# A change to a kernel

A Trainium2 kernel in raw Bass. Each change is traced through the code before it is run; then its result is given, and at the end why.

## The inputs

From the reference program:

~~~python
D_MODEL = 1024
BATCH = 1
SEQ = 256
DEPTH = 2
CHUNK = 64
Q_BLOCK = 128
D_FF = 2816
C_CONV = 512
CONV_WIDTH = 31
N_HEADS = 8
NOPE_DIM = 64
ROPE_DIM = 32
QK_DIM = NOPE_DIM + ROPE_DIM
V_DIM = 64
Q_LORA = 256
KV_LORA = 256
ROPE_THETA = 10000.0
EPS = 1e-6
D_IN = 2 * C_CONV + Q_LORA + KV_LORA + ROPE_DIM + 2 * D_MODEL
kernel_name = 'hybrid_conformer_mla_gated'
_drawn_inputs = setup_inputs
def setup_inputs(seed: int = 0) -> dict:
    key = jax.random.key(seed)
    ks = jax.random.split(key, 32)
    def nrm(k, shape, fan_in):
        return jax.random.normal(k, shape, jnp.float32) * fan_in ** -0.5
    def gain(k, shape):
        return 1.0 + 0.05 * jax.random.normal(k, shape, jnp.float32)
    def small(k, shape, s):
        return s * jax.random.normal(k, shape, jnp.float32)
    x = jax.random.normal(ks[0], (BATCH, SEQ, D_MODEL), jnp.float32)
    offset = jax.random.randint(ks[1], (BATCH, 1), 0, 1024, dtype=jnp.int32)
    positions = offset + jnp.arange(SEQ, dtype=jnp.int32)[None, :]
    return {
        'x': x,
        'positions': positions,
        'ffn1_norm': gain(ks[2], (DEPTH, D_MODEL)),
        'ffn1_w_gate': nrm(ks[3], (DEPTH, D_MODEL, D_FF), D_MODEL),
        'ffn1_w_up': nrm(ks[4], (DEPTH, D_MODEL, D_FF), D_MODEL),
        'ffn1_w_down': nrm(ks[5], (DEPTH, D_FF, D_MODEL), D_FF),
        'mix_norm': gain(ks[6], (DEPTH, D_MODEL)),
        'w_in': nrm(ks[7], (DEPTH, D_MODEL, D_IN), D_MODEL),
        'gate_bias': small(ks[8], (DEPTH, 2, D_MODEL), 0.1),
        'conv_w': nrm(ks[9], (DEPTH, CONV_WIDTH, C_CONV), CONV_WIDTH),
        'conv_b': small(ks[10], (DEPTH, C_CONV), 0.02),
        'conv_ln_g': gain(ks[11], (DEPTH, C_CONV)),
        'conv_ln_b': small(ks[12], (DEPTH, C_CONV), 0.02),
        'w_conv_out': nrm(ks[13], (DEPTH, C_CONV, D_MODEL), C_CONV),
        'cq_norm': gain(ks[14], (DEPTH, Q_LORA)),
        'ckv_norm': gain(ks[15], (DEPTH, KV_LORA)),
        'w_uq': nrm(ks[16], (DEPTH, Q_LORA, N_HEADS * QK_DIM), Q_LORA),
        'w_ukv': nrm(ks[17], (DEPTH, KV_LORA, N_HEADS * (NOPE_DIM + V_DIM)), KV_LORA),
        'q_norm': gain(ks[18], (DEPTH, QK_DIM)),
        'k_norm': gain(ks[19], (DEPTH, QK_DIM)),
        'w_mla_out': nrm(ks[20], (DEPTH, N_HEADS * V_DIM, D_MODEL), N_HEADS * V_DIM),
        'w_out': nrm(ks[21], (DEPTH, D_MODEL, D_MODEL), D_MODEL),
        'ffn2_norm': gain(ks[22], (DEPTH, D_MODEL)),
        'ffn2_w_gate': nrm(ks[23], (DEPTH, D_MODEL, D_FF), D_MODEL),
        'ffn2_w_up': nrm(ks[24], (DEPTH, D_MODEL, D_FF), D_MODEL),
        'ffn2_w_down': nrm(ks[25], (DEPTH, D_FF, D_MODEL), D_FF),
    }
def setup_inputs(seed=0):
    import zlib
    import numpy as np
    out = dict(_drawn_inputs(seed))
    spreads = {}
    factors = {'gate_bias': 3.198,
     'conv_b': 2.993,
     'conv_ln_b': 6.404,
     'cq_norm': 8.0,
     'ckv_norm': 7.192,
     'q_norm': 8.0,
     'k_norm': 8.0}
    for name, (base, spread) in spreads.items():
        noise = np.random.default_rng([zlib.crc32(name.encode()), seed]).standard_normal(out[name].shape)
        drawn = base * np.exp(spread * noise) if base else spread * noise
        out[name] = __import__('jax').numpy.asarray(drawn.astype(out[name].dtype))
    for name, factor in factors.items():
        out[name] = (out[name] * factor).astype(out[name].dtype)
    return out
~~~

## The kernel

This version passes the check below. Parts that the changes do not touch are left out, as marked.

~~~python
from contextlib import ExitStack
import numpy as np
import concourse.bass as bass
from concourse import mybir
ALU = mybir.AluOpType
ACT = mybir.ActivationFunctionType
AX = mybir.AxisListType
F32 = mybir.dt.float32
F32R = mybir.dt.float32r
BF16 = mybir.dt.bfloat16
I32 = mybir.dt.int32
U16 = mybir.dt.uint16
P = 128
DEPTH = 2
D = 1024
SEQ = 256
TT = SEQ // P
KD = D // P
F = 2816
FC = 256
# ... lines 21 to 24 left out
H = 8
NOPE, ROPE, VD = 64, 32, 64
QK = NOPE + ROPE
# ... lines 28 to 36 left out
UNIT = 4 * PR
RAW = 3
RING = 6
# ... lines 40 to 86 left out
V_LG = V_CB + CT
V_LB = V_LG + CT
V_CQ = V_LB + CT
V_CKV = V_CQ + 2
V_QK = V_CKV + 2
# ... lines 92 to 112 left out
def trunk(nc, a):
    with ExitStack() as ctx:
        def sb(name, shape, dt=F32):
            return ctx.enter_context(nc.sbuf_tensor(name, shape, dt))
        def sem(name):
            return ctx.enter_context(nc.semaphore(name))
        raw = sb("raw", [P, RAW, UNIT])
        whi = sb("whi", [P, RING, UNIT], F32R)
        wlo = sb("wlo", [P, RING, UNIT], F32R)
        x = sb("x", [P, TT, D])
        hThi = sb("hThi", [P, KD, SEQ], F32R)
        hTlo = sb("hTlo", [P, KD, SEQ], F32R)
# ... lines 125 to 141 left out
        fgain = sb("fgain", [P, 2, DEPTH, KD])
# ... lines 143 to 178 left out
        sgate = gates[:, 0, 0:TT * FC].rearrange("p (t f) -> p t f", t=TT)
# ... lines 180 to 188 left out
        bank = ctx.enter_context(nc.psum_tensor("bank", [P, 8, 512], F32))
        raw_landed = [sem(f"raw_landed{i}") for i in range(RAW)]
        whi_ready = sem("whi_ready")
        wlo_ready = sem("wlo_ready")
        unit_free = sem("unit_free")
        small_landed = sem("small_landed")
        x_landed = [sem(f"x_landed{t}") for t in range(TT)]
        x_first = sem("x_first")
        x_second = sem("x_second")
        gain_landed = sem("gain_landed")
        fgain_landed = [sem(f"fgain_landed{f}") for f in range(2)]
# ... lines 200 to 205 stand in the diff
        last_new = sem("last_new")
        bias_landed = sem("bias_landed")
        vec_landed = sem("vec_landed")
        vec_used = sem("vec_used")
        const_ready = sem("const_ready")
        dve_const = sem("dve_const")
# ... lines 212 to 218 left out
        ntr = sem("ntr")
        nhi = sem("nhi")
        nlo = sem("nlo")
# ... lines 222 to 302 left out
        wg = (a["ffn1_w_gate"], a["ffn2_w_gate"])
        wu = (a["ffn1_w_up"], a["ffn2_w_up"])
# ... lines 305 to 308 left out
        def unit_released(eng, l, u):
            eng.wait_ge(unit_free, l * U_LAYER + u + (RING + 1))
# ... lines 311 to 335 left out
        def per_turned(l, n, t, h):
            if (l, n) == (0, 0):
                return h * TT + t + 1
            return 2 * TT + 2 * (l * 3 + n - 1) + h + 1
        def norm_bank(l, n, t, h):
            return 6 + (t if (l, n) == (0, 0) else h)
# ... lines 342 to 348 left out
        def slot(u, n):
            return u % n
        def view(t, u0, n, k):
            return t[:, slot(u0, RING), 0:n].rearrange("p (k n) -> p k n", k=k)
# ... lines 353 to 358 left out
        def _(sp):
            def summed(l, u):
# ... lines 361 to 364 left out
                if name == "B22":
                    sp.wait_ge(sum_ready["T2"], per_block(l, f, c))
                    sp.wait_ge(sum_ready["T3"], per_block(l, f, c))
                elif name == "B21":
                    sp.wait_ge(sum_ready["T4"], per_block(l, f, c))
            def place(l, u, pairs):
                r = load_index(l, u)
                if r >= RAW:
                    before = loaded_unit(r - RAW)
                    sp.wait_ge(wlo_ready, before + 1)
                    summed(before // U_LAYER, before % U_LAYER)
                for dst, src in pairs:
                    sp.dma_start(dst, src).then_inc(raw_landed[r % RAW], 16)
            def gate_up(l, f, c, h):
                u = unit_gu(f, c, h)
                dst = raw[:, raw_slot(l, u), 0:2048].rearrange("p (k g n) -> p k g n", k=4, g=2)
                rows = slice(4 * h * P, 4 * (h + 1) * P)
                cols = slice(c * FC, (c + 1) * FC)
# ... lines 383 to 387 left out
            def chain_load(l, f, c, i):
                b = per_block(l, f, c) - 1
                if b % len(BLK) == 0:
                    if i == 0:
                        sp.wait_ge(sq_ready, per_norm(l, 2 * f, 1))
                    elif l or f:
                        sp.wait_ge(block_joined[1], nth_norm(l, 2 * f, 0) + 1)
                else:
                    last = unit_block(f, BLK[b % len(BLK) - 1], "T3" if i else "T4")
                    sp.wait_ge(wlo_ready, l * U_LAYER + last + 1)
                dst = chain[i].rearrange("p (k n) -> p k n", k=4)
                src = quarter_of((wg, wu)[i][f], l, c, 0)
                for k in (0, 2):
                    sp.dma_start(dst[:, k:k + 2, :], src[:, k:k + 2, :]).then_inc(chain_landed[i], 16)
            def lower_load(l, f, c, name):
                u = unit_block(f, c, name)
                dst = raw[:, raw_slot(l, u), 0:2048].rearrange("p (k n) -> p k n", k=4)
                src = quarter_of((wg if name == "B21" else wu)[f], l, c, 1)
                place(l, u, [(dst[:, k:k + 2, :], src[:, k:k + 2, :]) for k in (0, 2)])
            def down(l, f, c):
                u = unit_down(f, c)
                dst = raw[:, raw_slot(l, u), 0:2048].rearrange("p (k n) -> p k n", k=2)
                place(l, u, [
                    (dst[:, k, :], wd[f][l, c * FC + k * P:c * FC + (k + 1) * P, :]) for k in range(2)])
            def load_gain(l):
                unit_released(sp, l, unit_block(0, BLK[-1], "T4"))
                sp.dma_start(gain[:, :], norms[1][bass.ds(l, 1), :].to_broadcast([P, D])).then_inc(gain_landed, 16)
            def plane_turn(l, f, c):
                sp.wait_ge(planes_ready, per_turn(l, f, c) * TT)
                sp.wait_ge(joined, per_turn(l, f, c))
                sp.dma_start_transpose(turned[:, :, :], planes.rearrange("p b k t f -> p (b k t f)")
                                       ).then_inc(turned_landed, 16)
            def block_turn(g, h):
                sp.wait_ge(block_planes[h], g + 1)
                sp.dma_start_transpose(block_turned[h][:, :, :], block_words[h].bitcast(U16)).then_inc(block_landed[h], 16)
            def norm_turn(l, n, t):
                for h in range(2):
                    block_turn(nth_norm(l, n, t), h)
# ... lines 426 to 431 stand in the diff
                rows = slice((4 * h + 2 * q) * P, (4 * h + 2 * q + 2) * P)
                if u >= RAW:
                    sp.wait_ge(wlo_ready, u - RAW + 1)
                for g, w in enumerate((wg[0], wu[0])):
                    sp.dma_start(dst[:, 2 * q:2 * q + 2, g, :],
                                 w[0, rows, c * FC:(c + 1) * FC].rearrange("(k p) n -> p k n", p=P)).then_inc(landed, 16)
            def ffn(l, f):
                def first():
                    if l == 0 and f == 0:
# ... lines 441 to 447 stand in the diff
                            first_quarter(u, 0, first_landed[u])
                            first_quarter(u, 1, raw_landed[slot(u, RAW)])
                        for t in range(TT):
                            sp.dma_start(posi[:, t:t + 1], a["positions"][0, t * P:(t + 1) * P].unsqueeze(1)
                                         ).then_inc(small_landed, 16)
                    else:
                        gate_up(l, f, 0, 0)
# ... lines 455 to 460 left out
                first()
# ... lines 462 to 507 left out
            def block_of(l, u, w, r0, k, c0, n):
                dst = raw[:, raw_slot(l, u), 0:k * n].rearrange("p (k n) -> p k n", k=k)
# ... lines 510 to 513 left out
            for l in range(DEPTH):
# ... lines 515 to 518 left out
                sp.wait_ge(vec_used, l + 1)
                sp.dma_start(vec[:, :], a["vec"][l]).then_inc(vec_landed, 16)
                for n, w in enumerate((a["q_norm"], a["k_norm"])):
                    sp.dma_start(qkg[:, n, :], w[bass.ds(l, 1), NOPE:QK].to_broadcast([P, ROPE])).then_inc(vec_landed, 16)
# ... lines 523 to 541 left out
            sp.wait_ge(x_new, 6 * DEPTH + 1)
            sp.dma_start(a["out"][0, 0:P, :], x[:, 0, :]).then_inc(stored, 16)
            for h in range(2):
                sp.wait_ge(last_new, h + 1)
                sp.dma_start(a["out"][0, P:SEQ, h * 512:(h + 1) * 512], x[:, 1, h * 512:(h + 1) * 512]).then_inc(stored, 16)
            sp.wait_ge(gain_landed, 16 * DEPTH)
            sp.wait_ge(stored, 16 * 3)
        @block.gpsimd
        def _(pool):
# ... lines 551 to 603 left out
            for l in range(DEPTH):
# ... lines 605 to 650 left out
                def split(u):
                    n = USED[u]
                    pool.wait_ge(whi_ready, l * U_LAYER + u + 1)
                    nc.gpsimd.tensor_tensor(wlo[:, slot(u, RING), 0:n], raw[:, raw_slot(l, u), 0:n],
                                            whi[:, slot(u, RING), 0:n].bitcast(F32),
                                            ALU.subtract).then_inc(wlo_ready, 1)
# ... lines 657 to 664 left out
        def _(pe):
# ... lines 666 to 670 left out
            def keep_busy(n):
                for _ in range(n):
                    nc.tensor.matmul(bank[:, 3, :], zero[:, 0:P], zero[:, :], start=True, stop=True)
# ... lines 674 to 684 left out
            def norm(l, n, t):
# ... lines 686 to 689 left out
                for h in range(2):
                    if t:
                        pe.wait_ge(nlo, per_norm_half(l, n, 0, h))
# ... lines 693 to 696 left out
                    ins.then_inc(ntr, 1)
            def ffn(l, f):
                n = 2 * f
                def gate_up(c, t, between=None):
# ... lines 701 to 709 left out
                    for h in range(2):
                        if c == 0:
                            pe.wait_ge(nlo, per_norm_half(l, n, t, h))
# ... lines 713 to 718 left out
                        if t == 1:
                            ins.then_inc(unit_free, 1)
# ... lines 721 to 724 left out
                def block_product(c, name, b, lhs, start=True, stop=True):
# ... lines 726 to 730 left out
                    ins.then_inc(unit_free, 1)
                def mixed_T(h, t):
                    def of(k):
                        cols = slice(t * P, (t + 1) * P)
# ... lines 735 to 762 left out
                    block_product(c, "T3", 4, mixed_T(0, 1), start=False)
                    pe.wait_ge(gu_ready, per_gu(l, f, at6, 1))
                    block_product(c, "T4", 7, plain_T(1, 1))
                    down(c - 1, 0)
                    down(c - 1, 1)
                def first_turn(t, h):
                    pe.wait_ge((x_first, x_second)[t] if h == 0 else x_landed[t], 16)
# ... lines 770 to 779 stand in the diff
                                                   view(right, h, 2048, 4)[:, k, :],
                                                   start=first and (h, k) == (0, 0), stop=last and (h, k) == (1, 3))
                        return ins
                    pe.wait_ge(nhi, per_norm_half(0, 0, t, h))
                    if q == 0:
                        pe.wait_ge(first_hi, h + 1)
                    else:
                        pe.wait_ge(whi_ready, h + 1)
                    term(hThi, whi, first=True)
# ... lines 789 to 796 stand in the diff
                        unit_waits(pe, 0, h)
                    ins = term(hThi, wlo, last=t == 0)
                    if t == 1:
# ... lines 800 to 810 stand in the diff
                                first_turn(1, 1)
                                turn_factors(1)
                            elif (h, q) == (1, 1):
                                ins.then_inc(gu_done, 1)
                            ins = first_products(1, h, q)
                        ins.then_inc(unit_free, 1)
                def second_gate_up(t):
                    for h in range(2):
                        for k in range(4):
                            if t == 0 and k == 0:
                                pe.wait_ge(first_lo, 3 + h)
                            elif t == 0 and k == 2:
                                unit_waits(pe, 0, 2 + h)
                            ins = products(gu_bank(1, t), hT(4 * h + k, t), wt(2 + h, 2048, 4, k, slice(0, 2 * FC)),
                                           start=(h == 0 and k == 0), stop=(h == 1 and k == 3))
                        if t == 1:
                            ins.then_inc(unit_free, 1)
# ... lines 828 to 835 left out
                def down(c, t, last=False, between=None):
# ... lines 837 to 842 left out
                    for k, m in order:
                        if between and (k, m) == (1, 0):
                            between()
                        ins = products(bank[:, 2 * t + m, :], gT((c % 2) * 2 + k, t),
                                       wt(unit_down(f, c), 2048, 2, k, slice(m * 512, (m + 1) * 512)),
                                       start=(c == 0 and k == 0),
                                       stop=last and k == 1, skip=True)
                        if final and (k, m) == (1, 0):
                            ins.then_inc(last_half, 1)
                    if t == 1:
                        ins.then_inc(unit_free, 1)
                    elif last:
                        ins.then_inc(acc_done, 1)
# ... lines 856 to 862 stand in the diff
                        pe.wait_ge(fgain_ready, 2)
                    else:
                        gate_up(0, 0, between=lambda: norm(l, n, 1))
                        gate_up(0, 1)
                        for t in range(TT):
                            gate_up(1, t)
                def pair(c):
# ... lines 870 to 881 left out
                first()
# ... lines 883 to 898 left out
            def conv_in(l, j, base, b0, between=None):
                for g in range(2):
# ... lines 901 to 909 left out
                    ins.then_inc(unit_free, 1)
# ... lines 911 to 947 left out
            def rows_out(l, u, units, lhs, t, b0, done, between={}):
                for i in range(units):
# ... lines 950 to 958 left out
                    if t == 1:
                        ins.then_inc(unit_free, 1)
# ... lines 961 to 977 left out
            def mixer(l):
# ... lines 979 to 996 left out
                for t in range(TT):
# ... lines 998 to 1005 left out
                    ins.then_inc(unit_free if t else q_done, 1)
                for t in range(TT):
# ... lines 1008 to 1016 left out
                    ins.then_inc(unit_free if t else kv_done, 1)
                pe.wait_ge(q_ready, (l + 1) * 4)
                conv_in(l, 1, M_C23, 0)
                for u8 in range(8):
# ... lines 1021 to 1027 left out
                    for t in range(TT):
# ... lines 1029 to 1042 left out
                        if t == 1:
                            ins.then_inc(unit_free, 1)
# ... lines 1045 to 1060 left out
                for t in range(TT):
                    pe.wait_ge(gate_sum, l * 8 + (6 if t == 0 else 8))
                    rows_out(l, UM + M_MLA, 2, gT, t, 2 - 2 * t, mla_done,
                             between={0: lambda: out_half(0), 1: lambda: out_half(1)} if t == 0 else
# ... lines 1065 to 1075 left out
                rows_out(l, UM + M_CO, 2, hT, 0, 4, co_done,
                         between={0: lambda: conv_half(0), 1: lambda: conv_half(1)})
# ... lines 1078 to 1082 left out
                rows_out(l, UM + M_WO, 4, hT, 1, 2, acc_done,
                         between={0: lambda: second_tile(0), 2: lambda: second_tile(1)})
            pe.sem_inc(unit_free, RING)
            pe.wait_ge(dve_const, 1)
            keep_busy(4)
            pe.wait_ge(const_ready, 4)
            turn_factors(0)
            keep_busy(1)
# ... lines 1091 to 1095 left out
        def _(act):
            def rounded(l, u, src):
                act.wait_ge(unit_free, l * U_LAYER + u + 1)
                nc.scalar.activation(whi[:, slot(u, RING), 0:USED[u]], src, ACT.Copy).then_inc(whi_ready, 1)
            def split(l, u):
                raw_waits(act, l, u)
                rounded(l, u, raw[:, raw_slot(l, u), 0:USED[u]])
# ... lines 1103 to 1108 left out
                                     accum_out=ss[:, t:t + 1]).then_inc(sq_ready, 1)
            def first_split(u, q):
                if q == 0:
                    act.wait_ge(first_landed[u], 32)
                else:
                    raw_waits(act, 0, u)
                act.wait_ge(unit_free, u + 1)
# ... lines 1116 to 1121 stand in the diff
                for k in range(4 * h, 4 * h + 4):
                    ins = nc.scalar.activation(hThi[:, k, t * P:(t + 1) * P],
                                               bank[:, norm_bank(l, n, t, h), (k - 4 * h) * P:(k - 4 * h + 1) * P],
                                               ACT.Copy,
                                               scale=fgain[:, n // 2, l, k:k + 1])
                ins.then_inc(nhi, 1)
            def load_factors(f):
                act.dma_start(gain_rows[f], norms[2 * f].rearrange("l (k p) -> (l k) p", p=P)).then_inc(fgain_landed[f], 16)
            def factors(f):
                act.wait_ge(fgain_turned, f + 1)
                nc.scalar.activation(fgain[:, f, :, :].rearrange("p l k -> p (l k)"), bank[:, f, 0:DEPTH * KD],
                                     ACT.Copy).then_inc(fgain_ready, 1)
            def ffn_rounds(l, n, t):
                for h in range(2):
                    gained_round(l, n, t, h)
            def block_split(g, h, words):
                nc.scalar.activation(block_words[h].bitcast(U16).rearrange("p (b k f) -> p b k f", b=2, k=4),
                                     words.bitcast(U16).rearrange("p (k f b) -> p b k f", k=4, b=2),
                                     ACT.Copy).then_inc(block_planes[h], 1)
            def block_round(g, h, t, ready):
                act.wait_ge(block_joined[h], g + 1)
                nc.scalar.activation(hThi[:, 4 * h:4 * h + 4, t * P:(t + 1) * P],
                                     block_out[h].rearrange("p (k n) -> p k n", k=4), ACT.Copy).then_inc(ready, 1)
# ... lines 1145 to 1148 left out
            def block_gained(l, n, t):
                for h in range(2):
                    act.wait_ge(block_joined[h], nth_norm(l, n, t) + 1)
                    for k in range(4):
                        ins = nc.scalar.activation(hThi[:, 4 * h + k, t * P:(t + 1) * P],
                                                   block_out[h][:, k * P:(k + 1) * P], ACT.Copy,
                                                   scale=fgain[:, n // 2, l, 4 * h + k:4 * h + k + 1])
                    ins.then_inc(nhi, 1)
            def norm_round(l, n, t):
                for h in range(2):
                    act.wait_ge(ntr, per_turned(l, n, t, h))
                    nc.scalar.activation(hThi[:, 4 * h:4 * h + 4, t * P:(t + 1) * P],
                                         bank[:, 6 + h, :].rearrange("p (k n) -> p k n", k=4),
                                         ACT.Copy).then_inc(nhi, 1)
            def ffn(l, f):
                def silu(c, t):
# ... lines 1165 to 1172 left out
                    nc.scalar.activation(sgate[:, t, :], gu_bank(c, t)[:, 0:FC], ACT.Silu,
                                         scale=rs[:, t:t + 1]).then_inc(silu_ready, 1)
                def keep(c, i, name):
# ... lines 1176 to 1185 left out
                    nc.scalar.activation(kept[(0, 2, 1, 3)[i]], bank[:, 5 if i == 1 else 4, :],
                                         ACT.Copy).then_inc(kept_ready, 1)
                def block_silu(c, t):
                    act.wait_ge((c11_ready, c21_ready)[t], per_block(l, f, c))
                    o = kept[3 * t]
                    nc.scalar.activation(o, o, ACT.Silu, scale=rs[:, t:t + 1]).then_inc(silu_ready, 2)
# ... lines 1192 to 1203 left out
                def mixed_round():
                    act.wait_ge(mix_step, (l * 2 + f + 1) * 5)
                    nc.scalar.activation(sThi[:, :, :], mixed, ACT.Copy).then_inc(mixed_hi, 1)
                def split_planes(c, t):
# ... lines 1208 to 1211 left out
                    nc.scalar.activation(planes[:, :, :, t, :], words, ACT.Copy).then_inc(planes_ready, 1)
                def round_joined(c):
# ... lines 1214 to 1216 left out
                    nc.scalar.activation(gThi[:, (c % 2) * 2:(c % 2) * 2 + 2, :], g_turned.rearrange("p (k n) -> p k n", k=2),
                                         ACT.Copy).then_inc(ghi, 2)
                def round_gu(c, t):
                    act.wait_ge(gtr, (l * 2 + f) * TT + t + 1)
                    nc.scalar.activation(gThi[:, (c % 2) * 2:(c % 2) * 2 + 2, t * P:(t + 1) * P],
                                         bank[:, 6 - 2 * t, 0:2 * P].rearrange("p (k n) -> p k n", k=2),
                                         ACT.Copy).then_inc(ghi, 1)
                def first():
# ... lines 1225 to 1351 left out
            def mixer(l):
# ... lines 1353 to 1378 left out
                for j in range(2):
                    act.wait_ge(lat_tr, l * 2 + j + 1)
                    for k in range(2):
                        nc.scalar.activation(gThi[:, 2 * j + k, :], bank[:, 6 + j, k * SEQ:(k + 1) * SEQ], ACT.Copy,
                                             scale=vec[:, V_CQ + 2 * j + k:V_CQ + 2 * j + k + 1]).then_inc(lat_hi, 1)
                one()
                unit_released(act, l, UM + M_C01 + 1)
                nc.scalar.activation(cacc[:, 0:2, :].rearrange("p c n -> p (c n)"), bank[:, 5, :], ACT.Tanh,
                                     scale=0.5).then_inc(tanh_ready, 1)
                one()
                for t in range(TT):
                    for b, c0, c1 in q_pieces(t):
# ... lines 1391 to 1394 left out
                        nc.scalar.activation(qtok[:, t, :, :].rearrange("p h d -> p (h d)")[:, c0:c1], b,
                                             ACT.Copy).then_inc(q_ready, 1)
# ... lines 1397 to 1399 left out
                for t in range(TT):
# ... lines 1401 to 1404 left out
                    for m in range(2):
                        kv = bank[:, 3 + 2 * t + m, :].rearrange("p (h d) -> p h d", h=4)
                        nc.scalar.activation(ktok[:, t, 4 * m:4 * m + 4, 0:NOPE], kv[:, :, 0:NOPE],
                                             ACT.Copy).then_inc(kv_ready, 1)
                        nc.scalar.activation(vtok[:, t, 4 * m:4 * m + 4, :], kv[:, :, NOPE:NOPE + VD],
                                             ACT.Copy).then_inc(kv_ready, 1)
                    act.wait_ge(pool_step, l * N_ROT + 7)
                    nc.scalar.activation(ktok[:, t, 1:H, NOPE:QK],
                                         ktok[:, t, 0:1, NOPE:QK].to_broadcast([P, H - 1, ROPE]),
                                         ACT.Copy).then_inc(kr_ready, 1)
# ... lines 1415 to 1426 left out
                nc.scalar.activation(cacc[:, 2:4, :].rearrange("p c n -> p (c n)"), bank[:, 1, :], ACT.Tanh,
                                     scale=0.5).then_inc(tanh_ready, 1)
                def head_copy(h):
                    act.wait_ge(qkt_done, l * H + h + 1)
                    for j in range(2):
                        nc.scalar.activation(qkT[0:QK, h % 2, j * SEQ:(j + 1) * SEQ],
                                             bank[0:QK, 4, j * SEQ:(j + 1) * SEQ], ACT.Copy,
                                             scale=vec[0:QK, V_QK + j:V_QK + j + 1]).then_inc(qkt_ready, 1)
# ... lines 1435 to 1440 left out
                def head_probs(h):
                    act.wait_ge(pt_done, l * H + h + 1)
                    nc.scalar.activation(pT[:, h % 2, :], bank[:, 4, 0:3 * P], ACT.Copy).then_inc(pt_ready, 1)
                def head_scale(h):
                    act.wait_ge(rsum_ready, l * H + h + 1)
                    nc.scalar.activation(prob[:, 0, 0:P], prob[:, 0, 0:P], ACT.Copy, scale=rsum[h % 2][:, 0:1])
                    nc.scalar.activation(prob[:, 1, :], prob[:, 1, :], ACT.Copy,
                                         scale=rsum[h % 2][:, 1:2]).then_inc(prob_ready, 1)
                def head_hi(h):
                    act.wait_ge(pv_done, l * H + h + 1)
                    rows = slice(h % 2 * VD, (h % 2 + 1) * VD)
                    nc.scalar.activation(gThi[rows, h // 2, :], bank[rows, 6, 0:SEQ], ACT.Copy).then_inc(ot_hi, 1)
                def gate_tanh(g):
                    for t in range(TT):
                        act.wait_ge(gate_sum, l * 8 + (g * 2 + t + 1))
                        o = gates[:, t, g * C:(g + 1) * C]
                        nc.scalar.activation(o, o, ACT.Tanh, scale=0.5).then_inc(gate_ready, 1)
# ... lines 1458 to 1486 left out
                for h in range(2):
                    for ct in (2 * h, 2 * h + 1):
                        nc.scalar.activation(cacc[:, ct, :], bank[:, 6 + h, (ct % 2) * SEQ:(ct % 2 + 1) * SEQ], ACT.Silu,
                                             scale=vec[:, V_LG + ct:V_LG + ct + 1],
                                             bias=vec[:, V_LB + ct:V_LB + ct + 1]).then_inc(act_silu, 1)
                    act.wait_ge(act_silu, l * CT + 2 * h + 2)
                    nc.scalar.activation(hThi[:, 2 * h:2 * h + 2, :], cacc[:, 2 * h:2 * h + 2, :],
                                         ACT.Copy).then_inc(c_hi, 1)
                one()
                one()
                for h in range(2):
                    act.wait_ge(yt_done, l * 2 + h + 1)
                    nc.scalar.activation(hThi[:, 4 * h:4 * h + 4, 0:P],
                                         bank[:, h, :].rearrange("p (k n) -> p k n", k=4), ACT.Copy).then_inc(yt_hi, 1)
# ... lines 1501 to 1507 left out
                assert next(s) == UB[1] + 2
            load_factors(0)
            act.wait_ge(const_ready, 2)
            nc.scalar.activation(small[:, 89:90], expo[:, :], ACT.Silu)
            load_factors(1)
            factors(0)
# ... lines 1514 to 1521 stand in the diff
                    block_gained(l, 0, 0)
                    ffn_rounds(l, 0, 1)
                ffn(l, 0)
                for h in range(2):
                    block_round(nth("mix", l), h, 0, nhi)
                norm_squares(l, 1, 1)
# ... lines 1528 to 1537 left out
        def _(dve):
            def remainder(l, u, src):
                dve.wait_ge(whi_ready, l * U_LAYER + u + 1)
                n = USED[u]
                nc.vector.tensor_tensor(wlo[:, slot(u, RING), 0:n], src, whi[:, slot(u, RING), 0:n].bitcast(F32),
                                        ALU.subtract).then_inc(wlo_ready, 1)
            def split(l, u):
                remainder(l, u, raw[:, raw_slot(l, u), 0:USED[u]])
            def rest(out, in_, hi):
                return nc.vector.tensor_tensor(out, in_, hi.bitcast(F32), ALU.subtract)
# ... lines 1548 to 1551 left out
            def block_rest(h, t):
                return rest(hTlo[:, 4 * h:4 * h + 4, t * P:(t + 1) * P], block_out[h].rearrange("p (k n) -> p k n", k=4),
# ... lines 1554 to 1558 left out
            def block_gained_rest(l, n, t):
                for h in range(2):
                    dve.wait_ge(nhi, per_norm_half(l, n, t, h))
                    for k in range(4):
                        o = hTlo[:, 4 * h + k, t * P:(t + 1) * P]
                        ins = nc.vector.scalar_tensor_tensor(out=o, in0=block_out[h][:, k * P:(k + 1) * P],
                                                             scalar=fgain[:, n // 2, l, 4 * h + k:4 * h + k + 1],
                                                             in1=hThi[:, 4 * h + k, t * P:(t + 1) * P].bitcast(F32),
                                                             op0=ALU.mult, op1=ALU.subtract)
                    ins.then_inc(nlo, 1)
            def norm_scale(l, n, t):
                dve.wait_ge(sq_ready, per_norm(l, n, t))
                nc.vector.tensor_scalar(ms[:, t:t + 1], ss[:, t:t + 1], 1.0 / D, EPS, ALU.mult,
                                        ALU.add).then_inc(ms_ready, 1)
            def norm_apply(l, n, t):
# ... lines 1574 to 1576 left out
                nc.vector.scalar_tensor_tensor(out=htok[:, t * D:(t + 1) * D], in0=x[:, t, :],
                                               scalar=rs[:, t:t + 1], in1=gain[:, :], op0=ALU.mult,
                                               op1=ALU.mult).then_inc(h_ready, 1)
            def norm_rest(l, n, t):
                for h in range(2):
                    dve.wait_ge(nhi, per_norm_half(l, n, t, h))
                    rest(hTlo[:, 4 * h:4 * h + 4, t * P:(t + 1) * P],
                         bank[:, 6 + h, :].rearrange("p (k n) -> p k n", k=4),
                         hThi[:, 4 * h:4 * h + 4, t * P:(t + 1) * P]).then_inc(nlo, 1)
            def first_split(u, q):
                if q == 0:
                    dve.wait_ge(first_hi, u + 1)
                else:
                    dve.wait_ge(whi_ready, u + 1)
                cols = slice(q * 1024, (q + 1) * 1024)
                nc.vector.tensor_tensor(wlo[:, slot(u, RING), cols], raw[:, slot(u, RAW), cols],
                                        whi[:, slot(u, RING), cols].bitcast(F32),
                                        ALU.subtract).then_inc(wlo_ready if q else first_lo, 1)
            def first_squares():
                dve.wait_ge(x_first, 16)
# ... lines 1597 to 1602 stand in the diff
                for k in range(4 * h, 4 * h + 4):
                    ins = nc.vector.scalar_tensor_tensor(out=hTlo[:, k, t * P:(t + 1) * P],
                                                         in0=bank[:, norm_bank(l, n, t, h),
                                                                  (k - 4 * h) * P:(k - 4 * h + 1) * P],
                                                         scalar=fgain[:, n // 2, l, k:k + 1],
                                                         in1=hThi[:, k, t * P:(t + 1) * P].bitcast(F32),
                                                         op0=ALU.mult, op1=ALU.subtract)
                ins.then_inc(nlo, 1)
            def residual(l, stage, t, b0, u_last):
# ... lines 1612 to 1615 left out
                nc.vector.scalar_tensor_tensor(out=x[:, t, :], in0=bank[:, b0:b0 + 2, :].rearrange("p b n -> p (b n)"),
                                               scalar=0.5, in1=x[:, t, :], op0=ALU.mult,
                                               op1=ALU.add).then_inc(x_new, 1)
            def ffn(l, f):
                def mul(c, t):
# ... lines 1621 to 1627 left out
                    nc.vector.scalar_tensor_tensor(out=gu[:, t, :], in0=gu_bank(c, t)[:, FC:2 * FC],
                                                   scalar=rs[:, t:t + 1], in1=sgate[:, t, :], op0=ALU.mult,
                                                   op1=ALU.mult).then_inc(gu_ready, 1)
# ... lines 1631 to 1679 left out
                def whole_rows():
                    dve.wait_ge(nhi, per_norm_half(l, 2 * f, 1, 1))
                    dve.wait_ge(nlo, per_norm_half(l, 2 * f, 1, 1))
# ... lines 1683 to 1699 left out
                def up_first(c):
                    unit_released(dve, l, unit_block(f, c, "B22"))
                    dve.wait_ge(kept_ready, (per_block(l, f, c) - 1) * 4 + 3)
                    nc.vector.tensor_tensor(kept[1], bank[:, 5, :], kept[1], ALU.subtract).then_inc(c12_ready, 1)
                def up_second(c):
                    dve.wait_ge(kept_ready, per_block(l, f, c) * 4)
                    nc.vector.tensor_tensor(kept[2], kept[2], kept[3], ALU.subtract).then_inc(c22_ready, 1)
# ... lines 1707 to 1710 left out
                def block_mul(c, t):
                    dve.wait_ge(silu_ready, per_gu(l, f, c, t))
                    dve.wait_ge((c12_ready, c22_ready)[t], per_block(l, f, c))
                    nc.vector.scalar_tensor_tensor(out=kept[1 + t], in0=kept[1 + t], scalar=rs[:, t:t + 1],
                                                   in1=kept[3 * t], op0=ALU.mult, op1=ALU.mult).then_inc(gu_ready, 2)
# ... lines 1716 to 1836 left out
            def mixer(l):
# ... lines 1838 to 1869 left out
                ready = []
# ... lines 1871 to 1922 left out
                def head_max(h):
# ... lines 1924 to 1929 left out
                    nc.vector.tensor_tensor_reduce(out=prob[:, 0, 0:P], in0=bank[:, 5, 0:P], in1=mask[:, P:2 * P],
                                                   scale=neg_qscale[:, h:h + 1], scalar=3e38, op0=ALU.add,
                                                   op1=ALU.min, accum_out=neg_max[:, 0:1]).then_inc(max_ready, 1)
                    nc.vector.tensor_tensor_reduce(out=prob[:, 1, :], in0=bank[:, 5, P:3 * P], in1=mask[:, :],
                                                   scale=neg_qscale[:, H + h:H + h + 1], scalar=3e38, op0=ALU.add,
# ... lines 1935 to 1980 left out
                def gated(t, half, b0, ready_sem):
                    o = gates[:, t, half * D:(half + 1) * D]
                    nc.vector.scalar_tensor_tensor(out=o, in0=o, scalar=1.0,
                                                   in1=bank[:, b0:b0 + 2, :].rearrange("p b n -> p (b n)"),
                                                   op0=ALU.add, op1=ALU.mult).then_inc(ready_sem, 1)
                dve.wait_ge(lnr_ready, l + 1)
                for t in range(TT):
                    nc.vector.tensor_scalar(ctok[:, t, :, :], bank[:, 7 - 2 * t, :].rearrange("p (a n) -> p a n", a=2),
                                            moments[:, t, 0:1], rs[:, t:t + 1], ALU.subtract,
                                            ALU.mult).then_inc(ln_ready, 1)
# ... lines 1991 to 1993 left out
                for h in range(2):
                    dve.wait_ge(c_hi, l * 2 + h + 1)
                    rest(hTlo[:, 2 * h:2 * h + 2, :], cacc[:, 2 * h:2 * h + 2, :],
                         hThi[:, 2 * h:2 * h + 2, :]).then_inc(c_lo, 1)
# ... lines 1998 to 2001 left out
                for t in range(TT):
# ... lines 2003 to 2013 left out
                    if t == 0:
                        unit_waits(dve, l, POOL_LATE)
                        one()
                        for h in range(2):
                            dve.wait_ge(yt_hi, l * 4 + h + 1)
                            rest(hTlo[:, 4 * h:4 * h + 4, 0:P], bank[:, h, :].rearrange("p (k n) -> p k n", k=4),
                                 hThi[:, 4 * h:4 * h + 4, 0:P]).then_inc(yt_lo, 1)
# ... lines 2021 to 2034 left out
            dve.sem_inc(joined, 1)
            dve.sem_inc(vec_used, 1)
            dve.sem_inc(x_new, TT)
            for l in range(DEPTH):
                def rest_of(n, t):
                    for h in range(2):
# ... lines 2041 to 2048 stand in the diff
                    norm_scale(0, 0, 0)
                else:
                    block_gained_rest(l, 0, 0)
                    residual(l - 1, 2, 1, 2, UB[1] + U_FFN - 1)
                    norm_scale(l, 0, 0)
                    rest_of(0, 1)
                ffn(l, 0)
                for h in range(2):
                    block_join(nth("mix", l), h)
                    dve.wait_ge(nhi, per_norm_half(l, 1, 0, h))
                    block_rest(h, 0).then_inc(nlo, 1)
# ... lines 2060 to 2072 left out
            for h in range(2):
# ... lines 2074 to 2078 left out
                nc.vector.scalar_tensor_tensor(out=o, in0=bank[:, 2 + h, :], scalar=0.5, in1=o, op0=ALU.mult,
# ... lines 2080 to 2103 left out
~~~

## The check

Each version is built for the chip and then run in the instruction-level simulator with its race detector on. The run must end, and the outputs must be finite and agree with the reference within bounds. A version can fail by a data race, a semaphore race, a deadlock, NaN or inf, wrong values, a read of memory that it has not written, or a refusal by the build. The simulator fills memory that was never written with NaN and refuses most reads of bytes that still belong to an earlier tile.

## Change 1, to the kernel above

~~~diff
--- before.py
+++ after.py
@@ -200,6 +200,11 @@
         fgain_turned = sem("fgain_turned")
         fgain_ready = sem("fgain_ready")
         first_landed = [sem(f"first_landed{u}") for u in range(4)]
+        first_piece = sem("first_piece")
+        pair_hi = sem("pair_hi")
+        pair_lo = sem("pair_lo")
+        piece_hi = sem("piece_hi")
+        piece_lo = sem("piece_lo")
         first_hi = sem("first_hi")
         first_lo = sem("first_lo")
         last_half = sem("last_half")
@@ -426,6 +431,12 @@
             def x_half(t, h, landed):
                 sp.dma_start(x[:, t, h * 512:(h + 1) * 512],
                              a["x"][0, t * P:(t + 1) * P, h * 512:(h + 1) * 512]).then_inc(landed, 16)
+            def first_pieces():
+                dst = raw[:, slot(0, RAW), 0:2048].rearrange("p (k g n) -> p k g n", k=4, g=2)
+                for k in range(2):
+                    for g, w in enumerate((wg[0], wu[0])):
+                        sp.dma_start(dst[:, k, g, :], w[0, k * P:(k + 1) * P, 0:FC]
+                                     ).then_inc((first_piece, first_landed[0])[k], 16)
             def first_quarter(u, q, landed):
                 c, h = u // 2, u % 2
                 dst = raw[:, slot(u, RAW), 0:2048].rearrange("p (k g n) -> p k g n", k=4, g=2)
@@ -441,7 +452,10 @@
                         for h in range(2):
                             if h:
                                 x_half(0, 1, x_landed[0])
-                            first_quarter(h, 0, first_landed[h])
+                            if h == 0:
+                                first_pieces()
+                            else:
+                                first_quarter(h, 0, first_landed[h])
                             x_half(1, h, x_landed[1] if h else x_second)
                             first_quarter(h, 1, raw_landed[slot(h, RAW)])
                         for u in (2, 3):
@@ -770,10 +784,11 @@
                     if h:
                         pe.wait_ge(nlo, per_norm_half(0, 0, t, 0))
                     for k in range(4):
-                        ins = nc.tensor.transpose(bank[:, norm_bank(0, 0, t, h), k * P:(k + 1) * P],
+                        b = 2 if (t, h) == (0, 0) and k > 1 else norm_bank(0, 0, t, h)
+                        ins = nc.tensor.transpose(bank[:, b, k * P:(k + 1) * P],
                                                   x[:, t, (4 * h + k) * P:(4 * h + k + 1) * P], ident[:, :])
                     ins.then_inc(ntr, 1)
-                def first_products(t, h, q, between=None):
+                def first_products(t, h, q):
                     def term(left, right, first=False, last=False):
                         for k in (2 * q, 2 * q + 1):
                             ins = nc.tensor.matmul(bank[:, 4 + t, :], left[:, 4 * h + k, t * P:(t + 1) * P],
@@ -789,8 +804,6 @@
                     if t == 0:
                         pe.wait_ge(nlo, per_norm_half(0, 0, t, h))
                         term(hTlo, whi)
-                    if between:
-                        between()
                     if q == 0:
                         pe.wait_ge(first_lo, h + 1)
                     else:
@@ -800,11 +813,28 @@
                         pe.wait_ge(nlo, per_norm_half(0, 0, t, h))
                         ins = term(hTlo, whi, last=True)
                     return ins
+                def opening_products():
+                    def product(left, right, k, first=False):
+                        nc.tensor.matmul(bank[:, 4, :], left[:, k, 0:P], view(right, 0, 2048, 4)[:, k, :],
+                                         start=first, stop=False)
+                    pe.wait_ge(pair_hi, 1)
+                    pe.wait_ge(piece_hi, 1)
+                    product(hThi, whi, 0, first=True)
+                    pe.wait_ge(pair_lo, 1)
+                    product(hTlo, whi, 0)
+                    pe.wait_ge(piece_lo, 1)
+                    product(hThi, wlo, 0)
+                    pe.wait_ge(first_hi, 1)
+                    product(hThi, whi, 1)
+                    product(hTlo, whi, 1)
+                    first_turn(1, 0)
+                    pe.wait_ge(first_lo, 1)
+                    product(hThi, wlo, 1)
                 def first_gate_up():
                     for h in range(2):
                         for q in range(2):
                             first_quarter = (h, q) == (0, 0)
-                            ins = first_products(0, h, q, between=(lambda: first_turn(1, 0)) if first_quarter else None)
+                            ins = opening_products() if first_quarter else first_products(0, h, q)
                             if first_quarter:
                                 first_turn(0, 1)
                             elif (h, q) == (0, 1):
@@ -856,7 +886,7 @@
                 def first():
                     if l == 0 and f == 0:
                         first_turn(0, 0)
-                        keep_busy(10)
+                        keep_busy(4)
                         first_gate_up()
                         for t in range(TT):
                             second_gate_up(t)
@@ -1116,6 +1146,19 @@
                 cols = slice(q * 1024, (q + 1) * 1024)
                 nc.scalar.activation(whi[:, slot(u, RING), cols], raw[:, slot(u, RAW), cols],
                                      ACT.Copy).then_inc(whi_ready if q else first_hi, 1)
+            def opening_split(k):
+                act.wait_ge((first_piece, first_landed[0])[k], 32)
+                act.wait_ge(unit_free, 1)
+                cols = slice(k * 512, (k + 1) * 512)
+                nc.scalar.activation(whi[:, slot(0, RING), cols], raw[:, slot(0, RAW), cols],
+                                     ACT.Copy).then_inc((piece_hi, first_hi)[k], 1)
+            def opening_round(i, ready):
+                act.wait_ge(ntr, per_turned(0, 0, 0, 0))
+                act.wait_ge(fgain_ready, 1)
+                for k in (2 * i, 2 * i + 1):
+                    ins = nc.scalar.activation(hThi[:, k, 0:P], bank[:, (6, 2)[i], k * P:(k + 1) * P],
+                                               ACT.Copy, scale=fgain[:, 0, 0, k:k + 1])
+                ins.then_inc(ready, 1)
             def gained_round(l, n, t, h):
                 act.wait_ge(ntr, per_turned(l, n, t, h))
                 act.wait_ge(fgain_ready, n // 2 + 1)
@@ -1514,8 +1557,14 @@
             for l in range(DEPTH):
                 if l == 0:
                     for h in range(2):
-                        gained_round(0, 0, 0, h)
-                        first_split(h, 0)
+                        if h == 0:
+                            opening_round(0, pair_hi)
+                            opening_split(0)
+                            opening_split(1)
+                            opening_round(1, nhi)
+                        else:
+                            gained_round(0, 0, 0, h)
+                            first_split(h, 0)
                         gained_round(0, 0, 1, h)
                         first_split(h, 1)
                 else:
@@ -1597,6 +1646,22 @@
                 dve.wait_ge(x_landed[0], 16)
                 nc.vector.tensor_tensor_reduce(out=htok[:, 0:D], in0=x[:, 0, :], in1=x[:, 0, :], scale=1.0, scalar=0.0,
                                                op0=ALU.mult, op1=ALU.add, accum_out=ss[:, 0:1]).then_inc(sq_ready, 1)
+            def opening_split(k):
+                dve.wait_ge((piece_hi, first_hi)[k], 1)
+                cols = slice(k * 512, (k + 1) * 512)
+                nc.vector.tensor_tensor(wlo[:, slot(0, RING), cols], raw[:, slot(0, RAW), cols],
+                                        whi[:, slot(0, RING), cols].bitcast(F32),
+                                        ALU.subtract).then_inc((piece_lo, first_lo)[k], 1)
+            def opening_rest(i, high, ready):
+                dve.wait_ge(high, 1)
+                dve.wait_ge(fgain_ready, 1)
+                for k in (2 * i, 2 * i + 1):
+                    ins = nc.vector.scalar_tensor_tensor(out=hTlo[:, k, 0:P],
+                                                         in0=bank[:, (6, 2)[i], k * P:(k + 1) * P],
+                                                         scalar=fgain[:, 0, 0, k:k + 1],
+                                                         in1=hThi[:, k, 0:P].bitcast(F32),
+                                                         op0=ALU.mult, op1=ALU.subtract)
+                ins.then_inc(ready, 1)
             def gained_rest(l, n, t, h):
                 dve.wait_ge(nhi, per_norm_half(l, n, t, h))
                 dve.wait_ge(fgain_ready, n // 2 + 1)
@@ -2041,8 +2106,14 @@
                         gained_rest(l, n, t, h)
                 if l == 0:
                     for h in range(2):
-                        gained_rest(0, 0, 0, h)
-                        first_split(h, 0)
+                        if h == 0:
+                            opening_rest(0, pair_hi, pair_lo)
+                            opening_split(0)
+                            opening_split(1)
+                            opening_rest(1, nhi, nlo)
+                        else:
+                            gained_rest(0, 0, 0, h)
+                            first_split(h, 0)
                         gained_rest(0, 0, 1, h)
                         first_split(h, 1)
                     first_squares()
~~~

### Trace

1. The diff, hunk by hunk.
 - Semaphores: five new ones, `first_piece`, `pair_hi`, `pair_lo`, `piece_hi`, `piece_lo`.
 - SP: `first_pieces` loads unit 0's first quarter as four DMAs, the k=0 pair on `first_piece` and the k=1 pair on `first_landed[0]`. It replaces `first_quarter(0, 0, ...)`.
 - PE: `first_turn(0,0)` puts k=2,3 in bank 2 instead of bank 6. `first_products` loses `between`. `opening_products` replaces `first_products(0,0,0)`. `keep_busy(10)` becomes 4.
 - ACT: `opening_split` and `opening_round` replace `gained_round(0,0,0,0)` and `first_split(0,0)`.
 - DVE: `opening_split` and `opening_rest` replace `gained_rest(0,0,0,0)` and `first_split(0,0)`.

2. Loads. The destination view is `"p (k g n) -> p k g n", k=4, g=2` over 2048 columns, so n=256. `dst[:, k, g, :]` is [128, 256] and the source `w[0, k * P:(k + 1) * P, 0:FC]` is [128, 256]. Piece k fills columns k*512 to k*512+511. The old quarter covered rows 0:256 arranged as (k p), which gives the same bytes. Quarter 1 still fills k=2,3 on `raw_landed[0]`. The old guard `if u >= RAW` did not fire for u=0, so no wait went away.
 Each of the two semaphores receives 2*16 = 32, and ACT waits 32 on each. The Trainium skill's DMA page says that only the full count means all data landed; 32 is the total of both DMAs on each semaphore, so a partial sum cannot satisfy it.

3. Split on ACT. `opening_split(0)` waits `first_piece` 32 and `unit_free` 1, writes `whi` slot 0 columns 0:512, and increments `piece_hi`. `opening_split(1)` waits `first_landed[0]` 32, writes columns 512:1024, and increments `first_hi` to 1. The old call wrote 0:1024 and took `first_hi` to 1. So `first_split(1,0)` still takes it to 2, and the waits `first_hi, h + 1` keep their meaning. `unit_free` already holds RING=6 from `pe.sem_inc(unit_free, RING)`. `whi_ready` is still raised only by q=1.

4. Rounds on ACT. `opening_round(0)` waits `ntr` at per_turned = 0*2+0+1 = 1 and `fgain_ready` 1. It writes `hThi` k=0,1 from bank 6 columns 0:256 and raises `pair_hi`. `opening_round(1)` writes k=2,3 from bank 2 columns 256:512 and raises `nhi` to 1. The transposes address `bank[:, b, k * P:(k + 1) * P]`, so k=2,3 sit at columns 256:512 of bank 2: the columns match. The `ntr` increment hangs on the fourth transpose, and matmuls complete in issue order, so 1 covers both banks.

5. DVE. `opening_rest(0)` waits `pair_hi`, reads bank 6 and `hThi` 0,1, writes `hTlo` 0,1, raises `pair_lo`. `opening_split(0)` waits `piece_hi` and raises `piece_lo`; `opening_split(1)` waits `first_hi` 1 and raises `first_lo` to 1. `opening_rest(1)` waits `nhi` 1, reads bank 2, raises `nlo` to 1. Each `scalar_tensor_tensor` has one PSUM tensor input and one SBUF input, which is legal by the skill's PSUM page.

6. Can ACT and DVE meet in one PSUM bank? While DVE runs `opening_rest(0)` on bank 6, ACT may reach `opening_round(1)`, which reads bank 2. That pair is in different banks. `opening_rest(1)` on bank 2 waits `nhi`, which follows ACT's read of bank 2. ACT's next read is bank 7 for `gained_round(0,0,1,0)`. ACT returns to bank 6 only after `ntr` 3. No overlap here.

7. Can PE meet them? After `first_turn(0,0)`, `keep_busy(4)` writes bank 3 and the products write bank 4. `first_turn(1,0)` inside `opening_products` writes bank 7, after a wait on `x_second`; `ntr` becomes 2. `first_turn(0,1)` rewrites bank 6 after `pe.wait_ge(nlo, per_norm_half(0, 0, t, 0))`. That value follows DVE's reads of 6 and 2, and through `nhi` also ACT's. A later write of bank 2, by `down` at t=1 with bank 2*t+m, is behind the same wait. `factors` reads bank 0 and bank 1, so bank 2 is not theirs. The left-out line for `gu_bank(1, t)` does not matter, since `second_gate_up` also issues after that wait.

8. PE operands. The k=0 product of `hThi` and `whi` follows `pair_hi` and `piece_hi`; `hTlo` k=0 follows `pair_lo`; `wlo` columns 0:512 follow `piece_lo`. For k=1, `hThi` and `hTlo` came with the pair, `whi` 512:1024 with `first_hi` 1, `wlo` with `first_lo` 1. `view(right, 0, 2048, 4)[:, k, :]` is exactly columns k*512 onward. The next call `first_products(1,0,0)` uses k=0,1 of `whi` and `wlo`, already awaited, with `nhi` for t=1. `first_products(0,0,1)` uses k=2,3 with `nhi` 1, `nlo` 1, `whi_ready` 1 and `unit_waits`.

9. Accumulation in bank 4. The only start is the first product, k=0. The old `start=first and (h, k) == (0, 0)` was that same matmul. Six products, three per k, equal the old hi*hi + lo*hi + hi*lo for k=0,1. Quarter 1 then has start False since k=2. `first_turn(1,0)` touches bank 7, whose flags lie in another bank, so bank 4's bits survive. In bank 2 the transposes accumulate nothing, and `down` begins with `start=(c == 0 and k == 0)`.

10. Is `ins = opening_products()`, which yields None, used? At (0,0) the branch calls `first_turn(0,1)`, and then `ins = first_products(1, h, q)` replaces it before `ins.then_inc(unit_free, 1)`. `ins.then_inc(gu_done, 1)` needs (1,1), where `first_products` returns an instruction. No other printed call passes `between` to `first_products`.

11. Could the queues lock? ACT order is round 0, split 0, split 1, round 1, and it needs only `ntr` 1, `fgain_ready` 1, `unit_free` 1 and DMAs, none of which needs the opening products. DVE order rest 0, split 0, split 1, rest 1 matches ACT's increments. PE waits pair_hi, piece_hi, pair_lo, piece_lo, first_hi, x_second, first_lo, `x_landed[0]`, then nlo, all reachable. SP's first loads carry no wait. No cycle arises.

12. Reuse of raw slot 0 by unit 3 waits `wlo_ready` 1, raised by DVE's `first_split(0,1)`, later on the strictly FIFO queue than both opening splits, which themselves follow ACT's reads. Five more semaphores count against the 256 on the core, of which some are reserved; the total cannot be formed from the printed lines.

13. Forecast: the riskiest new access is the read of bank 2 by ACT and then DVE, ordered by `ntr`, `nhi` and the `nlo` wait in `first_turn(0,1)`. The counts and sums match the old ones, so a pass is expected. Residual risk is an unseen early use of bank 2 or the semaphore total.

Verdict before the run: it passes the check (chance of passing: 90 in 100).

### Result

The version passed the check.

## Why change 1 passed

A near version failed with a data race:

~~~text
PsumBankConflict: PSUM bank conflict (core 0): DVE READ(bank) and the earlier Activation READ(bank) both use PSUM bank 6, partitions 0-31, and nothing orders them: the earlier instruction is Activation instruction #10 and engine DVE is only synchronized with Activation instructions through #6.
Prior Instruction I-6591 : ACT Activation out=[dt.float32r@hThi_set+768:[[2048, 128], [1, 128]]] in=[dt.float32@bank_set+3456:[[4096, 128], [1, 128]], 0, dt.float32@fgain_set+3:[[32, 128], [1, 1]], 0] func=ActivationFunctionType.Copy  update:S[nhi]++1
[cut]
~~~

From that version to this one:

~~~diff
--- before.py
+++ after.py
@@ -785,8 +785,9 @@
                         pe.wait_ge(nlo, per_norm_half(0, 0, t, 0))
                     for k in range(4):
-                        ins = nc.tensor.transpose(bank[:, norm_bank(0, 0, t, h), k * P:(k + 1) * P],
+                        b = 2 if (t, h) == (0, 0) and k > 1 else norm_bank(0, 0, t, h)
+                        ins = nc.tensor.transpose(bank[:, b, k * P:(k + 1) * P],
                                                   x[:, t, (4 * h + k) * P:(4 * h + k + 1) * P], ident[:, :])
                     ins.then_inc(ntr, 1)
-                def first_products(t, h, q, between=None):
+                def first_products(t, h, q):
                     def term(left, right, first=False, last=False):
                         for k in (2 * q, 2 * q + 1):
@@ -804,6 +805,4 @@
                         pe.wait_ge(nlo, per_norm_half(0, 0, t, h))
                         term(hTlo, whi)
-                    if between:
-                        between()
                     if q == 0:
                         pe.wait_ge(first_lo, h + 1)
@@ -1158,5 +1157,5 @@
                 act.wait_ge(fgain_ready, 1)
                 for k in (2 * i, 2 * i + 1):
-                    ins = nc.scalar.activation(hThi[:, k, 0:P], bank[:, norm_bank(0, 0, 0, 0), k * P:(k + 1) * P],
+                    ins = nc.scalar.activation(hThi[:, k, 0:P], bank[:, (6, 2)[i], k * P:(k + 1) * P],
                                                ACT.Copy, scale=fgain[:, 0, 0, k:k + 1])
                 ins.then_inc(ready, 1)
@@ -1659,5 +1658,5 @@
                 for k in (2 * i, 2 * i + 1):
                     ins = nc.vector.scalar_tensor_tensor(out=hTlo[:, k, 0:P],
-                                                         in0=bank[:, norm_bank(0, 0, 0, 0), k * P:(k + 1) * P],
+                                                         in0=bank[:, (6, 2)[i], k * P:(k + 1) * P],
                                                          scalar=fgain[:, 0, 0, k:k + 1],
                                                          in1=hThi[:, k, 0:P].bitcast(F32),
~~~

The most fragile place is DVE's `opening_rest(0, pair_hi, pair_lo)`, which starts on `pair_hi` while ACT may run on to `opening_round(1, nhi)`. What keeps it safe is `bank[:, (6, 2)[i], k * P:(k + 1) * P]`, used by both engines, with the transposes placed to match by `b = 2 if (t, h) == (0, 0) and k > 1 else norm_bank(0, 0, t, h)`. DVE reads bank 6 while ACT reads bank 2; DVE comes to bank 2 only after `nhi`.

In the near version both halves lay in `norm_bank(0, 0, 0, 0)`, bank 6. The message's ACT instruction #10 reads bank offset 3456 = 6*512 + 384, which is k=3, and updates `nhi`: it is the last of `opening_round(1, nhi)`. DVE was synchronized only through #6. The message names no DVE instruction, but counting back from #10 over the k=2 read and the two splits makes #6 the last activation of `opening_round(0, pair_hi)`, the one that raises `pair_hi`. DVE had therefore passed `pair_hi` and not yet `piece_hi`, and its read of bank 6 there is `opening_rest(0, ...)`.

The rule is in the message and in the Trainium skill's PSUM page alike: two engines may not use one bank and quadrant at once, reads against reads included. Rewriting bank 6 in `first_turn(0, 1)` is held by `pe.wait_ge(nlo, per_norm_half(0, 0, t, 0))`, behind both engines' reads. The chip was not run.

The trace in hindsight. The forecast was right. Step 6 decided it: it asked whether ACT's second round can meet DVE's first rest, the two reads that collided in bank 6 in the near version, and closed it by banks 2 and 6. Step 7 supplied the PE side. The recount agrees: 32 per landing semaphore, six products in bank 4, `ntr` 1, 2 and 3 for the first three turns, `wlo_ready` 1 for unit 3. Step 7 set the left-out `gu_bank(1, t)` aside by issue order but rested on the left-out value of `per_norm_half`; step 8 rested on that value and on `unit_waits`. The pass settles, for the simulator, step 13's doubts about an early use of bank 2 and the semaphore total.

To carry over. When one semaphore handoff between ACT and DVE over a PSUM tile is split in two, check which bank the first engine reads next while the second starts on the first half; reads of different columns in one bank still conflict.
